# A change to a kernel

A Trainium2 kernel in raw Bass. Each change is traced through the code before it is run; then its result is given, and at the end why.

## The inputs

From the reference program:

~~~python
D_MODEL = 2048
BATCH = 1
SEQ = 256
DEPTH = 2
N_MIXERS = 2
N_A_LAYERS = (DEPTH + 1) // 2
N_B_LAYERS = DEPTH // 2
DA_HEAD_DIM = 128
DA_HEADS = D_MODEL // (2 * DA_HEAD_DIM)
SW_HEAD_DIM = 64
SW_HEADS = D_MODEL // SW_HEAD_DIM
SW_KV_HEADS = SW_HEADS // 8
SW_GROUP = SW_HEADS // SW_KV_HEADS
SW_QKV_WIDTH = (SW_HEADS + 2 * SW_KV_HEADS) * SW_HEAD_DIM
WINDOW = 128
Q_BLOCK = 128
D_FF = 4 * D_MODEL
ROPE_THETA = 10000.0
LN_EPS = 1e-5
ALPHA = (2 * DEPTH) ** 0.25
BETA = (8 * DEPTH) ** -0.25
N_MOD = 6
kernel_name = "hybrid_diffattn_swa_sink_deepnorm_adaln"
_drawn_inputs = setup_inputs
def setup_inputs(seed: int = 0) -> dict:
    key = jax.random.key(seed)
    ks = jax.random.split(key, 24)
    f32 = jnp.float32
    def nrm(k, shape, s):
        return jax.random.normal(k, shape, f32) * s
    D = D_MODEL
    return {
        "x": nrm(ks[0], (BATCH, SEQ, D), 1.0),
        "c": nrm(ks[1], (BATCH, D), 1.0),
        "w_ada": nrm(ks[2], (DEPTH, D, N_MOD * D), 0.2 * D ** -0.5),
        "b_ada": nrm(ks[3], (DEPTH, N_MOD * D), 0.02),
        "ln_mix_g": 1.0 + nrm(ks[4], (DEPTH, D), 0.02),
        "ln_mix_b": nrm(ks[5], (DEPTH, D), 0.02),
        "ln_mlp_g": 1.0 + nrm(ks[6], (DEPTH, D), 0.02),
        "ln_mlp_b": nrm(ks[7], (DEPTH, D), 0.02),
        "w_up": nrm(ks[8], (DEPTH, D, D_FF), D ** -0.5),
        "w_down": nrm(ks[9], (DEPTH, D_FF, D), BETA * D_FF ** -0.5),
        "a_w_qkv": nrm(ks[10], (N_A_LAYERS, D, 3 * D), D ** -0.5),
        "a_w_o": nrm(ks[11], (N_A_LAYERS, D, D), BETA * D ** -0.5),
        "a_lambda_q1": nrm(ks[12], (N_A_LAYERS, DA_HEAD_DIM), 0.1),
        "a_lambda_k1": nrm(ks[13], (N_A_LAYERS, DA_HEAD_DIM), 0.1),
        "a_lambda_q2": nrm(ks[14], (N_A_LAYERS, DA_HEAD_DIM), 0.1),
        "a_lambda_k2": nrm(ks[15], (N_A_LAYERS, DA_HEAD_DIM), 0.1),
        "a_subln_g": 1.0 + nrm(ks[16], (N_A_LAYERS, 2 * DA_HEAD_DIM), 0.02),
        "b_w_qkv": nrm(ks[17], (N_B_LAYERS, D, SW_QKV_WIDTH), D ** -0.5),
        "b_b_qkv": nrm(ks[18], (N_B_LAYERS, SW_QKV_WIDTH), 0.02),
        "b_sinks": nrm(ks[19], (N_B_LAYERS, SW_HEADS), 0.5),
        "b_w_o": nrm(ks[20], (N_B_LAYERS, D, D), BETA * D ** -0.5),
        "b_b_o": nrm(ks[21], (N_B_LAYERS, D), 0.02),
    }
def setup_inputs(seed=0):
    import zlib
    import numpy as np
    out = dict(_drawn_inputs(seed))
    spreads = {}
    factors = {'a_lambda_q2': 3.091,
     'a_lambda_k2': 3.1,
     'a_subln_g': 22.42,
     'b_b_qkv': 7.227,
     'b_sinks': 8.0,
     'b_b_o': 3.819}
    for name, (base, spread) in spreads.items():
        noise = np.random.default_rng([zlib.crc32(name.encode()), seed]).standard_normal(out[name].shape)
        drawn = base * np.exp(spread * noise) if base else spread * noise
        out[name] = __import__('jax').numpy.asarray(drawn.astype(out[name].dtype))
    for name, factor in factors.items():
        out[name] = (out[name] * factor).astype(out[name].dtype)
    return out
~~~

## The kernel

This version passes the check below. Parts that the changes do not touch are left out, as marked.

~~~python
import math
from contextlib import ExitStack
import numpy as np
import concourse.bass as bass
from concourse import mybir
F32 = mybir.dt.float32
F32R = mybir.dt.float32r
BF16 = mybir.dt.bfloat16
ALU = mybir.AluOpType
ACT = mybir.ActivationFunctionType
AX_X = mybir.AxisListType.X
ds = bass.ds
P = 128
D = 2048
S = 256
NT = S // P
DEPTH = 2
KT = D // P
NC = 512
NCH = D // NC
SUB = 8
SPLITS = 4
RAW = 4
DFF = 4 * D
QUARTERS = DFF // D
HA, DHA = 8, 128
HB, DHB, KVB = 32, 64, 4
THETA = 10000.0
EPS = 1e-5
ALPHA = (2 * DEPTH) ** 0.25
LAM_INIT = 0.8 - 0.6 * math.exp(-0.3 * 0)
SCALE_A = DHA ** -0.5
SCALE_B = DHB ** -0.5
# ... lines 34 to 40 stand in the diff
ADA_SLOW = ([0, 2, 4, 6], [0, 2, 4, 6], [0, 1, 2, 4, 6], [0, 2, 4])
class Count:
    def __init__(self):
        self.n = 0
    def at(self, plus=0, times=1, over=1):
        return ((self.n // over) + plus) * times
class State:
    def __init__(self):
        self.block = Count()
        self.ada = Count()
        self.t0 = Count()
        self.t1 = Count()
        self.rope = Count()
        self.up = Count()
        self.bc = [0, 0]
        self.bc_units = [0, 0]
        self.h = 0
        self.affine = 0
        self.steps = 0
def trunk(nc, x_in, c_in, w_ada, b_ada, ln_mix_g, ln_mix_b, ln_mlp_g, ln_mlp_b, w_up, w_down,
          a_w_qkv, a_w_o, a_lambda_q1, a_lambda_k1, a_lambda_q2, a_lambda_k2, a_subln_g,
          b_w_qkv, b_b_qkv, b_sinks, b_w_o, b_b_o, ident_in, mask_in, rope_a_in, rope_b_in, out):
    with ExitStack() as ctx:
# ... lines 64 to 69 left out
        def sem(name):
            return ctx.enter_context(nc.semaphore(name))
        raw = sb("raw", [P, RAW, 4, NC])
        w_hi = sb("w_hi", [P, SPLITS, 2, NC], F32R)
        w_lo = sb("w_lo", [P, SPLITS, 2, NC], F32R)
        h_hi = sb("h_hi", [P, KT, S], F32R)
        h_lo = sb("h_lo", [P, KT, S], F32R)
        f_at = place[0]
        f_hi = sb("f_hi", [P, KT, S], F32R)
        f_lo = sb("f_lo", [P, KT, S], F32R)
# ... lines 80 to 82 left out
        ada_w = sb("ada_w", [P, ADA_SLOTS, ADA_W])
        acc = sb("acc", [P, 2, ADA_W])
        gate = sb("gate", [P, D])
        bc = sb("bc", [P, 2, 2, NC])
        work = sb("work", [P, 3, NT, NC])
        ident = sb("ident", [P, P])
# ... lines 89 to 95 left out
        lnvec = sb("lnvec", [P, 4, DEPTH, KT])
        bvec = sb("bvec", [P, DEPTH * 6 * KT])
        mod = sb("mod", [P, 8 * KT])
        s1 = sb("s1", [P, KT])
        s2 = sb("s2", [P, KT])
        stats = sb("stats", [P, NT, NCH, 6])
        mv = sb("mv", [P, NT, 2])
        rstd = sb("rstd", [P, 4])
        nmr = sb("nmr", [P, NT])
# ... lines 105 to 109 left out
        R, RR, SQ = work[:, 0], work[:, 1], work[:, 2]
# ... lines 111 to 126 left out
        pair = ctx.enter_context(nc.psum_tensor("pair", [P, 2, NT, NC], F32))
        turn = ctx.enter_context(nc.psum_tensor("turn", [P, 2, 2 * NC], F32))
        T = [turn[:, 0].rearrange("p (k s) -> p k s", s=S), turn[:, 1].rearrange("p (k s) -> p k s", s=S)]
        raw_arrived = [sem(f"raw_arrived{i}") for i in range(RAW)]
        hi_ready = sem("hi_ready")
        lo_ready = sem("lo_ready")
        used = sem("used")
        evacuated = sem("evacuated")
        ada_arrived = [sem(f"ada_arrived{i}") for i in range(ADA_SLOTS)]
        ada_added = sem("ada_added")
        t_full = [sem("t0_full"), sem("t1_full")]
        t_free = [sem("t0_free"), sem("t1_free")]
        roped = sem("roped")
# ... lines 140 to 145 stand in the diff
        rstd_ready = sem("rstd_ready")
        nmr_ready = sem("nmr_ready")
        bc_arrived = [sem("bc_arrived0"), sem("bc_arrived1")]
        bc_free = [sem("bc_free0"), sem("bc_free1")]
        step = sem("step")
# ... lines 151 to 158 left out
        x_affine = sem("x_affine")
        stored = sem("stored")
# ... lines 161 to 169 left out
        den_ready = sem("den_ready")
# ... lines 171 to 176 stand in the diff
            if not (isinstance(value, int) and value <= 0):
                eng.wait_ge(s, value)
# ... lines 179 to 185 left out
        block = ctx.enter_context(nc.Block())
        @block.sync
        def _(sp):
# ... lines 189 to 266 left out
            for i in range(5):
                load_block(lambda q: w_rows(b_w_qkv[0], q * 4 * P, i * NC), ADA_EVEN if i else ADA_EVEN[4:], of)
            for j in range(NCH):
# ... lines 270 to 279 stand in the diff
            def split_hi(n):
                b = st.block
                act.wait_ge(raw_arrived[n // 2], b.at(1, 16))
                act.wait_ge(used, b.at(0, SUB) + n + 1)
                act.activation(w_hi[:, n % SPLITS], raw[:, n // 2, 2 * (n % 2):2 * (n % 2) + 2],
                               ACT.Copy).then_inc(hi_ready, 1)
            def block_done(b):
                act.wait_ge(used, (b + 1) * SUB + SPLITS)
            def block_(before=None, later=None, n0=0, n1=SUB, hooks=None):
                for n in range(n0, n1):
                    split_hi(n)
                    if before and n == 1:
                        before(st.block.at(-1), (st.block.n - 1) % 2)
                    if later and n == later[0]:
                        later[1]()
                    if hooks and n in hooks:
                        hooks[n]()
                if n1 == SUB:
                    st.block.n += 1
# ... lines 299 to 322 left out
            def v_copy(j):
                def run(b, pp):
                    block_done(b)
                    act.activation(v_a[:, :, j * NC:(j + 1) * NC], pair[:, pp], ACT.Copy).then_inc(evacuated, 1)
                return run
            def load_bc(slot, *rows):
                wait(act, bc_free[slot], st.bc[slot])
                for i, (row, n) in enumerate(rows):
                    dst = bc[:, slot].rearrange("p a n -> p (a n)")[:, NC * i:NC * i + n]
                    act.dma_start(dst, row.partition_broadcast(P)).then_inc(bc_arrived[slot], 16)
                st.bc[slot] += 1
# ... lines 334 to 369 stand in the diff
            act.activation(lam[:, 2:4], lam[:, 0:2], ACT.Exp).then_inc(silu_e, 1)
# ... lines 371 to 373 left out
            act.activation(bvec[:].rearrange("p (l k) -> p l k", l=DEPTH), turn[:, 0, 2 * P:4 * P].rearrange("p (l k) -> p l k", l=DEPTH)[:, :, 0:6 * KT],
                           ACT.Copy).then_inc(t_free[0], 1)
# ... lines 376 to 382 stand in the diff
                    block_(before=qk_copy, later=(7, turned_copy(qk_t[:, it * 16 + 4 * i:it * 16 + 4 * i + 4])))
            block_(before=v_copy(0), hooks={0: load_gate_bias(0, 2, 0)})
# ... lines 385 to 415 left out
                def hi(u):
                    j, qt = units[u]
                    act.wait_ge(slots["ot"][0], u + 1)
                    for e in range(2):
                        last = act.activation(h_hi[:, 2 * j + e, qt * P:(qt + 1) * P],
                                              turn[:, 1, NC + e * P:NC + (e + 1) * P], ACT.Copy,
                                              scale=gsub[:, e:e + 1])
                    last.then_inc(oh_ready, 1)
# ... lines 424 to 432 left out
            block_(n1=SPLITS)
            attention_a()
# ... lines 435 to 444 stand in the diff
                for it in range(QUARTERS - 1):
                    for i in range(8):
                        block_(before=up_relu if i < 4 else None, later=(4, up_square(i)) if i < 4 else None)
                for i in range(7):
# ... lines 449 to 461 stand in the diff
                return lambda: load_bc(0, (b_b_qkv[0, j * NC:(j + 1) * NC], NC))
            block_(n0=SPLITS, hooks={5: load_affine(2), 6: load_affine(3), 7: load_qkv_bias(0)})
# ... lines 464 to 473 left out
            def attention_b():
# ... lines 475 to 499 left out
                def hi(u):
                    g, qt = units[u]
                    act.wait_ge(slots["ot"][0], 2 * HA + u + 1)
                    act.activation(h_hi[:, 2 * g:2 * g + 2, qt * P:(qt + 1) * P],
                                   turn[:, 1, NC:NC + 2 * P].rearrange("p (e q) -> p e q", e=2),
                                   ACT.Copy).then_inc(oh_ready, 1)
                for i in range(len(units) + 4):
# ... lines 507 to 509 left out
                        exps(i)
# ... lines 511 to 530 stand in the diff
            def link(ins):
                st.steps += 1
                ins.then_inc(step, 1)
                dve.wait_ge(step, st.steps)
            def split_lo(n):
                dve.wait_ge(hi_ready, st.block.at(0, SUB) + n + 1)
                dve.tensor_tensor(w_lo[:, n % SPLITS], raw[:, n // 2, 2 * (n % 2):2 * (n % 2) + 2],
                                  w_hi[:, n % SPLITS].bitcast(F32), ALU.subtract).then_inc(lo_ready, 1)
# ... lines 539 to 550 left out
            def mod_out(layer, part, slot, half):
                def run():
                    dve.wait_ge(t_full[1], st.t1.at(1))
                    dve.tensor_tensor(mod[:, span(slot * KT + half * 8, 8)], turn[:, 1, 0:8],
                                      bvec[:, span(layer * 6 * KT + part * KT + half * 8, 8)],
                                      ALU.add).then_inc(t_free[1], 1)
                    st.t1.n += 1
                return run
            def gate_out(half, slot=None):
                def run():
                    sl = half if slot is None else slot
                    bc_wait(sl, 1)
                    dve.wait_ge(t_full[1], st.t1.at(1))
                    dve.scalar_tensor_tensor(gate[:, half * ADA_W:(half + 1) * ADA_W], turn[:, 1], 1.0,
                                             bc[:, sl].rearrange("p a n -> p (a n)"),
                                             ALU.add, ALU.add).then_inc(t_free[1], 1)
                    st.t1.n += 1
                    dve.wait_ge(t_free[1], st.t1.at())
                    dve.sem_inc(bc_free[sl], 1)
                return run
# ... lines 571 to 573 left out
            def block_done(b):
                dve.wait_ge(used, (b + 1) * SUB + SPLITS)
            def block_(before=None, later=None, n0=0, n1=SUB, ada=(), hooks=None):
                for n in range(n0, n1):
                    split_lo(n)
                    if before and n == 2:
                        before(st.block.at(-1), (st.block.n - 1) % 2)
                    if later and n == 4:
                        later()
                    for m in ada:
                        if m == n:
                            ada_tile()
                    if hooks and n in hooks:
                        hooks[n]()
                if n1 == SUB:
                    st.block.n += 1
            def over_t(row):
                return row.unsqueeze(1).broadcast_to([P, NT, NC])
            def cols(t, j):
                return t[:, :, j * NC:(j + 1) * NC]
# ... lines 594 to 611 left out
            def down_last(j):
                def run(b, pp):
                    down_add(j)(b, pp)
                    dve.wait_ge(evacuated, b + 3)
                    link(dve.tensor_tensor(cols(y, j), cols(y, j), over_t(gate[:, j * NC:(j + 1) * NC]), ALU.mult))
                    dve.wait_ge(x_affine, st.affine)
                    residual(j)
                return run
            def out_a(j):
                def run(b, pp):
                    block_done(b)
                    dve.tensor_tensor(cols(y, j), pair[:, pp], over_t(gate[:, j * NC:(j + 1) * NC]),
                                      ALU.mult).then_inc(evacuated, 1)
                    dve.wait_ge(evacuated, b + 3)
                    residual(j)
                return run
            def out_b(j):
                def run(b, pp):
                    block_done(b)
                    if j % 2 == 0:
                        bc_wait(j // 2, 1)
                    dve.tensor_tensor(cols(y, j), pair[:, pp], over_t(bc[:, j // 2, j % 2]),
                                      ALU.add).then_inc(evacuated, 1)
                    dve.wait_ge(evacuated, b + 3)
                    if j % 2 == 1:
                        dve.sem_inc(bc_free[j // 2], 1)
                    link(dve.tensor_tensor(cols(y, j), cols(y, j), over_t(gate[:, j * NC:(j + 1) * NC]), ALU.mult))
# ... lines 639 to 644 stand in the diff
                wait(dve, roped, st.rope.at())
                dve.tensor_tensor(R, pair[:, pp], over_t(bc[:, 0, 0]), ALU.add).then_inc(evacuated, 1)
# ... lines 647 to 673 stand in the diff
                    if j >= 2:
                        dve.wait_ge(h_ready, st.h + j - 1)
                    for i in range(4):
                        ins = dve.tensor_scalar(chunk(work[:, 1 + j % 2])[:, i], T[j % 2][:, i],
                                                s1[:, 4 * j + i:4 * j + i + 1], shift[:, 4 * j + i:4 * j + i + 1],
                                                ALU.mult, ALU.add)
# ... lines 680 to 686 stand in the diff
                u(1)
                lo(0)
                u(2)
                lo(1)
                u(3)
# ... lines 692 to 707 stand in the diff
            dve.wait_ge(loads, 16 * 9)
# ... lines 709 to 711 left out
            dve.tensor_reduce(lam[:, 0:2], prod, AX_X, ALU.add).then_inc(lam_in, 1)
# ... lines 713 to 723 left out
            dve.wait_ge(t_free[0], 1)
            st.t0.n += 1
            link(dve.tensor_scalar(gsub[:], cvec[:, 32:34], 1.0 - LAM_INIT, None, ALU.mult))
            for it in range(2):
                for half in range(2):
                    for kt in range(KT):
                        ada_tile()
# ... lines 731 to 737 stand in the diff
                    block_(ada=ADA_FAST[i % 2],
                           hooks={6: mod_out(0, it + 3, it + 2, i // 2)} if i % 2 else None)
# ... lines 740 to 788 left out
                st.h += len(units)
# ... lines 790 to 801 stand in the diff
                    for i in range(8):
                        hooks = {6: mod_out(1, it + it // 2, it + 4, i // 4)} if beside and i % 4 == 3 else None
                        block_(before=down_add(i - 4) if i >= 4 else None, later=up_lo(i) if i < 4 else None,
# ... lines 805 to 816 stand in the diff
            block_(before=qkv_bias, ada=ADA_EVEN, hooks={6: gate_out(1, 1)})
# ... lines 818 to 865 left out
            attention_b()
# ... lines 867 to 878 stand in the diff
            def link(ins):
                st.steps += 1
                ins.then_inc(pstep, 1)
                pool.wait_ge(pstep, st.steps)
# ... lines 883 to 890 stand in the diff
                flat = [t[:, :, 0:n * 2 * half].rearrange("p t (h e) -> p t h e", e=half) for t in (R, RR)]
# ... lines 892 to 896 left out
                last = pool.tensor_tensor(by[1][:, :, :, 1], by[0][:, :, :, 0], tab(1, n), ALU.mult)
# ... lines 898 to 903 left out
            for it in range(8):
                last = rotate(it + 3, it + 3, rope_a, 4, DHA // 2, None)
                last.then_inc(rope_step, 1)
                pool.wait_ge(rope_step, it + 1)
                pool.tensor_tensor(RR, RR, SQ, ALU.add).then_inc(roped, 1)
            for u in range(2 * HA):
                sm = small[:, u % 2]
                pool.wait_ge(ssq_ready, u + 1)
                wait(pool, slots["pv"][1], u - 1)
# ... lines 913 to 922 stand in the diff
                last = rotate(48 + i + 3, T0_B + i, rope_b, 8, DHB // 2, None)
                last.then_inc(rope_step, 1)
                done += 1
                pool.wait_ge(rope_step, done)
                pool.tensor_tensor(RR, RR, SQ, ALU.add).then_inc(roped, 1)
            last = rotate(52 + 3, T0_B + 4, rope_b, 4, DHB // 2, None)
            last.then_inc(rope_step, 1)
            pool.wait_ge(rope_step, done + 1)
            pool.wait_ge(y_clear, 2)
            for a in range(2):
                ins = pool.tensor_tensor(kz[:, :, :, a, a * DHB:(a + 1) * DHB],
                                         RR[:, :, 0:KVB * DHB].rearrange("p t (g e) -> p t g e", g=KVB),
# ... lines 935 to 941 stand in the diff
        def _(pe):
            st = State()
            tcount = (st.t0, st.t1)
            def turn_tile(i, src):
                wait(pe, t_free[i], tcount[i].at())
                for k in range(4):
                    for t in range(NT):
                        mm = pe.transpose(T[i][:, k, t * P:(t + 1) * P], src[:, t, k * P:(k + 1) * P], ident[:])
                mm.then_inc(t_full[i], 1)
# ... lines 951 to 961 left out
            def gate_sum():
# ... lines 963 to 968 left out
                mm.then_inc(t_full[1], 1)
                st.ada.n += KT
                st.t1.n += 1
            def turn_up():
                pe.wait_ge(evacuated, st.block.at(-1) + 3)
                turn_tile(0, R)
            def turn_roped():
# ... lines 976 to 985 stand in the diff
                    if needs and n in needs:
                        needs[n]()
                    for k in range(2):
                        kt = 2 * n + k
                        for t in range(NT):
# ... lines 991 to 993 left out
                            mm = pe.matmul(o, lo[:, kt, at], w_hi[:, n % SPLITS, k], start=False,
                                           stop=kt == KT - 1)
# ... lines 996 to 1010 stand in the diff
            pe.wait_ge(vec_in, 16 * 8)
            pe.wait_ge(silu_ready, 1)
            for i in range(4):
                mm = pe.transpose(turn[:, 0, i * P:(i + 1) * P], R[:, 0, i * P:(i + 1) * P], ident[:])
            mm.then_inc(t_full[0], 1)
            st.t0.n += 1
            pe.wait_ge(x_loaded, 16)
            pe.wait_ge(pstep, 1)
# ... lines 1019 to 1025 stand in the diff
                    hooks = {5: turn_roped}
                    if i % 2:
# ... lines 1028 to 1071 left out
            def turn_out(u, total, base):
                pe.wait_ge(slots["pv"][1], total + 1)
                pe.wait_ge(h_ready, base + u)
                for e in range(2):
                    mm = pe.transpose(turn[:, 1, NC + e * P:NC + (e + 1) * P], on_(u)[:, e * P:(e + 1) * P], ident[:])
                mm.then_inc(slots["ot"][0], 1)
            pe.wait_ge(evacuated, st.block.at(2))
            pe.wait_ge(t_free[0], st.t0.at())
            pe.wait_ge(t_free[1], st.t1.at())
            attention_a()
# ... lines 1082 to 1102 stand in the diff
                for it in range(QUARTERS - 1):
# ... lines 1104 to 1113 stand in the diff
                    hooks[4] = gate_sum
                block_(h_hi, h_lo, hooks=hooks)
            pe.wait_ge(kz_ready, 1)
            for a in range(2):
                wait(pe, t_free[0], st.t0.at())
                for k in range(4):
                    for t in range(NT):
                        mm = pe.transpose(T[0][:, k, t * P:(t + 1) * P], kz[:, t, 2 * a + k // 2, k % 2], ident[:])
                mm.then_inc(t_full[0], 1)
                st.t0.n += 1
            def attention_b():
# ... lines 1125 to 1148 left out
                def values(u):
# ... lines 1150 to 1152 left out
                    for h in range(4):
                        for k in range(qt + 1):
                            mm = pe.matmul(turn[:, 1, h * DHB:(h + 1) * DHB], et_b[u % 2][:, h, k * P:(k + 1) * P],
                                           v_b[:, k, (g // 2) * DHB:(g // 2 + 1) * DHB], start=k == 0, stop=k == qt)
                    mm.then_inc(slots["pv"][0], 1)
                for i in range(len(units) + 3):
# ... lines 1159 to 1161 left out
                        turn_e(i - 1)
# ... lines 1163 to 1169 stand in the diff
            pe.wait_ge(vb_ready, 1)
# ... lines 1171 to 1181 stand in the diff
def shape_constants():
    f = np.float32
    i = np.arange(P)
    before = np.where(i[None, :] > i[:, None], f(0), f(MASKED))
# ... lines 1186 to 1190 left out
    return dict(ident=np.eye(P, dtype=f), mask=np.concatenate([before, diagonal], 1).astype(f),
                rope_a=rope(DHA), rope_b=rope(DHB))
# ... lines 1193 to 1208 left out
~~~

## The check

Each version is built for the chip and then run in the instruction-level simulator with its race detector on. The run must end, and the outputs must be finite and agree with the reference within bounds. A version can fail by a data race, a semaphore race, a deadlock, NaN or inf, wrong values, a read of memory that it has not written, or a refusal by the build. The simulator fills memory that was never written with NaN and refuses most reads of bytes that still belong to an earlier tile.

## Change 1, to the kernel above

~~~diff
--- before.py
+++ after.py
@@ -34,7 +34,9 @@
 ADA_W = 1024
 ADA_SLOTS = 4
 MASKED = -1e30
-T0_B = 1 + 3 * 2 + 8 + 4 * QUARTERS
+T0_B = 1 + 2 + 8 + 4 * QUARTERS
+CHUNKS = [(0, 0), (0, 1), (1, 0), (1, 1), (0, 2), (1, 2), (0, 3), (1, 3)]
+HALF = 4
 MOD = {(0, "a"): 0, (0, "m"): 2, (1, "a"): 4, (1, "m"): 6}
 ADA_FAST = ([0, 1, 2, 3, 4, 5, 6, 7, 7], [0, 0, 1, 2, 2, 3, 4])
 ADA_EVEN = [0, 1, 2, 3, 5, 6, 7, 7]
@@ -140,6 +142,10 @@
         rope_step = sem("rope_step")
         f_ready = sem("f_ready")
         h_hi_ready = sem("h_hi_ready")
+        first_half = sem("first_half")
+        last_arrived = sem("last_arrived")
+        chunk_turned = sem("chunk_turned")
+        chunk_scaled = sem("chunk_scaled")
         h_ready = sem("h_ready")
         xn_ready = sem("xn_ready")
         var_ready = sem("var_ready")
@@ -171,6 +177,10 @@
         y_clear = sem("y_clear")
         kz_ready = sem("kz_ready")
         vb_ready = sem("vb_ready")
+        def bank(c):
+            return turn[:, (c % 4) // 2, (c % 2) * NC:(c % 2 + 1) * NC].rearrange("p (k s) -> p k s", s=P)
+        def scaled(c):
+            return work[:, 1 + (c % 4) // 2, c % 2].rearrange("p (k s) -> p k s", s=P)
         def chunk(tile):
             return tile.rearrange("p t n -> p (t n)").rearrange("p (k s) -> p k s", s=S)
         def wait(eng, s, value):
@@ -270,10 +280,11 @@
                 load_block(lambda q: w_rows(b_w_o[0], q * 4 * P, j * NC), ADA_EVEN if j < 3 else ADA_EVEN[:4], of)
             mlp(1)
             out_v = out.rearrange("o (t p) d -> p (o t) d", p=P)
-            for j in range(NCH):
-                sp.wait_ge(x_affine, 3 * NCH + j + 1)
-                sp.dma_start(out_v[:, :, j * NC:(j + 1) * NC], x[:, :, j * NC:(j + 1) * NC]).then_inc(stored, 16)
-            sp.wait_ge(stored, 16 * NCH)
+            for i in range(NT * NCH):
+                t, j = i // NCH, i % NCH
+                sp.wait_ge(x_affine, 3 * NCH + i + 1)
+                sp.dma_start(out_v[:, t, j * NC:(j + 1) * NC], x[:, t, j * NC:(j + 1) * NC]).then_inc(stored, 16)
+            sp.wait_ge(stored, 16 * NT * NCH)
         @block.scalar
         def _(act):
             st = State()
@@ -334,36 +345,59 @@
             def load_gate_bias(layer, part, half):
                 col = part * D + half * ADA_W
                 return lambda: load_bc(half, (b_ada[layer, col:col + ADA_W], ADA_W))
+            def load_last_rows():
+                act.wait_ge(ada_added, ADA_SLOTS + 12 * 2 * KT)
+                for j in range(NCH):
+                    for i, row in enumerate((ln_mlp_g[1], ln_mlp_b[1])):
+                        act.dma_start(ada_w[:, j, i * NC:(i + 1) * NC],
+                                      row[j * NC:(j + 1) * NC].partition_broadcast(P)).then_inc(last_arrived, 16)
             ln_rows = {}
             def load_affine(j):
                 g, b = ln_rows["now"]
                 return lambda: load_bc(j % 2, (g[j * NC:(j + 1) * NC], NC), (b[j * NC:(j + 1) * NC], NC))
-            def norm(site):
-                def xn(j):
-                    if site == 0:
-                        return
-                    for t in range(NT):
-                        act.activation(x[:, t, j * NC:(j + 1) * NC], x[:, t, j * NC:(j + 1) * NC], ACT.Identity,
-                                       bias=nmr[:, t:t + 1], scale=rstd[:, t:t + 1]).then_inc(xn_ready, 1)
+            def norm_first():
                 def hi(j):
                     t = (st.t0, st.t1)[j % 2]
                     act.wait_ge(t_free[j % 2], t.at(1))
                     t.n += 1
                     act.activation(h_hi[:, 4 * j:4 * j + 4], chunk(work[:, 1 + j % 2]),
                                    ACT.Copy).then_inc(h_hi_ready, 1)
-                if site:
-                    act.wait_ge(nmr_ready, site)
-                if site == 4:
-                    for j in range(NCH):
-                        xn(j)
-                    return
-                xn(0)
-                xn(1)
-                xn(2)
-                hi(0)
-                xn(3)
-                for j in (1, 2, 3):
+                for j in range(NCH):
                     hi(j)
+            def xn(t, j):
+                act.activation(x[:, t, j * NC:(j + 1) * NC], x[:, t, j * NC:(j + 1) * NC], ACT.Identity,
+                               bias=nmr[:, t:t + 1], scale=rstd[:, t:t + 1]).then_inc(xn_ready, 1)
+            def norm(site, base):
+                def xn_chunk(c):
+                    xn(*CHUNKS[c])
+                def scale(c):
+                    j = CHUNKS[c][1]
+                    act.wait_ge(chunk_turned, 8 * (site - 1) + c + 1)
+                    wait(act, h_ready, base + c - 3)
+                    for i in range(4):
+                        k = 4 * j + i
+                        ins = act.activation(scaled(c)[:, i], bank(c)[:, i], ACT.Identity,
+                                             bias=s2[:, k:k + 1], scale=s1[:, k:k + 1])
+                    ins.then_inc(chunk_scaled, 1)
+                split_hi(0)
+                split_hi(1)
+                act.wait_ge(nmr_ready, 2 * site - 1)
+                xn_chunk(0)
+                xn_chunk(1)
+                scale(0)
+                split_hi(2)
+                scale(1)
+                act.wait_ge(nmr_ready, 2 * site)
+                xn_chunk(2)
+                split_hi(3)
+                xn_chunk(3)
+                scale(2)
+                xn_chunk(4)
+                scale(3)
+                for c in (5, 6, 7):
+                    xn_chunk(c)
+                    scale(c - 1)
+                scale(7)
             act.wait_ge(vec_in, 16 * 8)
             act.activation(RR[0:KT, 0, 0:P], R[0:KT, 0, 0:P], ACT.Exp, scale=-1.0).then_inc(silu_e, 1)
             act.wait_ge(lam_in, 1)
@@ -376,7 +410,7 @@
             st.t0.n += 1
             st.t1.n += 4
             block_(n1=SPLITS)
-            norm(0)
+            norm_first()
             block_(n0=SPLITS)
             for it in range(2):
                 for i in range(4):
@@ -435,10 +469,8 @@
             block_(n0=SPLITS)
             for j in range(1, NCH):
                 block_()
-            def mlp(layer, site):
-                st.t1.n += (6, 2)[layer]
-                block_(n1=SPLITS)
-                norm(site)
+            def mlp(layer, site, base):
+                norm(site, base)
                 load_affine(0)()
                 load_affine(1)()
                 block_(n0=SPLITS, hooks={5: load_affine(2), 6: load_affine(3)})
@@ -449,13 +481,13 @@
                     hk = {}
                     if i in (0, 2):
                         hk = {0: load_gate_bias(layer, 5, i // 2)}
+                    if layer == 1 and i == 5:
+                        hk = {0: load_last_rows}
                     block_(before=up_relu if i < 4 else None, later=(4, up_square(i)) if i < 4 else None, hooks=hk)
             ln_rows["now"] = (ln_mix_g[0], ln_mix_b[0])
-            mlp(0, 1)
-            st.t1.n += 8
+            mlp(0, 1, 20)
             ln_rows["now"] = (ln_mlp_g[0], ln_mlp_b[0])
-            block_(n1=SPLITS)
-            norm(2)
+            norm(2, 28)
             load_affine(0)()
             load_affine(1)()
             def load_qkv_bias(j):
@@ -511,20 +543,17 @@
                     if 0 <= i - 1 < len(units):
                         turned(i - 1)
             attention_b()
-            st.t1.n += 2
             load_bc(0, (b_b_o[0, 0:2 * NC], 2 * NC))
             load_bc(1, (b_b_o[0, 2 * NC:4 * NC], 2 * NC))
             block_(n0=SPLITS)
             for j in range(1, NCH):
                 block_()
             ln_rows["now"] = (ln_mix_g[1], ln_mix_b[1])
-            mlp(1, 3)
-            ln_rows["now"] = (ln_mlp_g[1], ln_mlp_b[1])
-            load_affine(0)()
-            load_affine(1)()
-            norm(4)
-            load_affine(2)()
-            load_affine(3)()
+            mlp(1, 3, 52)
+            for t in range(NT):
+                act.wait_ge(nmr_ready, 6 + t + 1)
+                for j in range(NCH):
+                    xn(t, j)
         @block.vector
         def _(dve):
             st = State()
@@ -639,6 +668,40 @@
                     dve.wait_ge(x_affine, st.affine)
                     residual(j)
                 return run
+            J = NCH - 1
+            def known_a():
+                link(dve.tensor_scalar(cols(x, J), cols(x, J), ALPHA, None, ALU.mult))
+            def known_b():
+                link(dve.tensor_tensor(cols(y, J), over_t(bc[:, 1, 1]), over_t(gate[:, J * NC:]), ALU.mult))
+                dve.sem_inc(bc_free[1], 1)
+                dve.wait_ge(x_affine, st.affine)
+                link(dve.scalar_tensor_tensor(cols(x, J), cols(x, J), ALPHA, cols(y, J), ALU.mult, ALU.add))
+            def known_mlp():
+                dve.wait_ge(evacuated, st.block.at(-5))
+                link(dve.tensor_tensor(cols(y, J), cols(y, J), over_t(gate[:, J * NC:]), ALU.mult))
+                dve.wait_ge(x_affine, st.affine)
+                link(dve.scalar_tensor_tensor(cols(x, J), cols(x, J), ALPHA, cols(y, J), ALU.mult, ALU.add))
+            def tail(site, t):
+                b = st.block.at(-1)
+                if t == 0:
+                    dve.wait_ge(first_half, site)
+                else:
+                    block_done(b)
+                at = (slice(None), t, slice(J * NC, (J + 1) * NC))
+                ins = dve.tensor_tensor(y[at], pair[:, b % 2, t], gate[:, J * NC:], ALU.mult)
+                if t == 0:
+                    link(ins)
+                else:
+                    ins.then_inc(evacuated, 1)
+                    dve.wait_ge(evacuated, b + 3)
+                link(dve.tensor_tensor(x[at], x[at], y[at], ALU.add))
+                link(dve.bn_stats(stats[:, t, J], x[at]))
+                link(dve.bn_aggr(mv[:, t], stats[:, t].rearrange("p c s -> p (c s)")))
+                dve.tensor_scalar(rstd[:, 2 + t:3 + t], mv[:, t, 1:2], EPS, None, ALU.add).then_inc(var_ready, 1)
+            def shift_mean(site, t):
+                dve.wait_ge(rstd_ready, 2 * site - 1 + t)
+                dve.scalar_tensor_tensor(nmr[:, t:t + 1], mv[:, t, 0:1], -1.0, rstd[:, t:t + 1], ALU.mult,
+                                         ALU.mult).then_inc(nmr_ready, 1)
             def qkv_bias(b, pp):
                 block_done(b)
                 bc_wait(0, 1)
@@ -647,27 +710,9 @@
                 dve.wait_ge(evacuated, b + 3)
                 dve.sem_inc(bc_free[0], 1)
                 st.rope.n += 1
-            def norm(site, layer=0, g=0):
-                k = 2 * site
-                if site == 0:
-                    link(dve.tensor_scalar(s1[:], mod[:, KT:2 * KT], 1.0, None, ALU.add))
-                    shift = mod[:, 0:KT]
-                if 1 <= site <= 3:
-                    scale, shift0 = mod[:, (k + 1) * KT:(k + 2) * KT], mod[:, k * KT:(k + 1) * KT]
-                    link(dve.scalar_tensor_tensor(s1[:], scale, 1.0, lnvec[:, g, layer], ALU.add, ALU.mult))
-                    link(dve.scalar_tensor_tensor(s2[:], scale, 1.0, lnvec[:, g + 1, layer], ALU.add, ALU.mult))
-                    link(dve.tensor_tensor(s2[:], s2[:], shift0, ALU.add))
-                    shift = s2[:]
-                if site:
-                    for t in range(NT):
-                        ins = dve.bn_aggr(mv[:, t], stats[:, t].rearrange("p c s -> p (c s)"))
-                    link(ins)
-                    dve.tensor_scalar(rstd[:, 2:4], mv[:, :, 1], EPS, None, ALU.add).then_inc(var_ready, 1)
-                    dve.wait_ge(rstd_ready, site)
-                    dve.scalar_tensor_tensor(nmr[:], mv[:, :, 0], -1.0, rstd[:, 0:2], ALU.mult,
-                                             ALU.mult).then_inc(nmr_ready, 1)
-                if site == 4:
-                    return
+            def norm_first():
+                link(dve.tensor_scalar(s1[:], mod[:, KT:2 * KT], 1.0, None, ALU.add))
+                shift = mod[:, 0:KT]
                 def u(j):
                     t = (st.t0, st.t1)[j % 2]
                     dve.wait_ge(t_full[j % 2], t.at(1))
@@ -680,7 +725,7 @@
                     ins.then_inc(t_free[j % 2], 1)
                     t.n += 1
                 def lo(j):
-                    dve.wait_ge(h_hi_ready, 4 * site + j + 1)
+                    dve.wait_ge(h_hi_ready, j + 1)
                     dve.tensor_tensor(h_lo[:, 4 * j:4 * j + 4], chunk(work[:, 1 + j % 2]),
                                       h_hi[:, 4 * j:4 * j + 4].bitcast(F32), ALU.subtract).then_inc(h_ready, 1)
                 u(0)
@@ -692,16 +737,49 @@
                 lo(2)
                 lo(3)
                 st.h += 4
+            def coefficients(site, layer, g):
+                k = 2 * site
+                dve.wait_ge(t_free[1], st.t1.at())
+                scale, shift = mod[:, (k + 1) * KT:(k + 2) * KT], mod[:, k * KT:(k + 1) * KT]
+                link(dve.scalar_tensor_tensor(s1[:], scale, 1.0, lnvec[:, g, layer], ALU.add, ALU.mult))
+                link(dve.scalar_tensor_tensor(s2[:], scale, 1.0, lnvec[:, g + 1, layer], ALU.add, ALU.mult))
+                link(dve.tensor_tensor(s2[:], s2[:], shift, ALU.add))
+            def norm(site, layer, g):
+                def split_chunk(c):
+                    t, j = CHUNKS[c]
+                    at = (slice(None), slice(4 * j, 4 * j + 4), slice(t * P, (t + 1) * P))
+                    dve.wait_ge(chunk_scaled, 8 * (site - 1) + c + 1)
+                    link(dve.tensor_copy(h_hi[at], scaled(c)))
+                    dve.tensor_tensor(h_lo[at], scaled(c), h_hi[at].bitcast(F32), ALU.subtract).then_inc(h_ready, 1)
+                coefficients(site, layer, g)
+                tail(site, 0)
+                split_lo(0)
+                shift_mean(site, 0)
+                split_lo(1)
+                tail(site, 1)
+                split_chunk(0)
+                shift_mean(site, 1)
+                split_lo(2)
+                split_chunk(1)
+                split_lo(3)
+                for c in range(2, 8):
+                    split_chunk(c)
+                st.h += 8
             def affine(site, j):
                 def run():
                     bc_wait(j % 2, 2)
-                    dve.wait_ge(xn_ready, 8 * (site - 1) + 2 * j + 2)
                     link(dve.tensor_tensor(cols(x, j), cols(x, j), over_t(bc[:, j % 2, 0]), ALU.mult))
                     dve.tensor_tensor(cols(x, j), cols(x, j), over_t(bc[:, j % 2, 1]), ALU.add).then_inc(x_affine, 1)
                     st.affine += 1
                     dve.wait_ge(x_affine, st.affine)
                     dve.sem_inc(bc_free[j % 2], 1)
                 return run
+            def affine_last(t, j):
+                at = (slice(None), t, slice(j * NC, (j + 1) * NC))
+                dve.wait_ge(last_arrived, 16 * 8)
+                dve.wait_ge(xn_ready, 8 * 3 + 4 * t + j + 1)
+                link(dve.tensor_tensor(x[at], x[at], ada_w[:, j, 0:NC], ALU.mult))
+                dve.tensor_tensor(x[at], x[at], ada_w[:, j, NC:2 * NC], ALU.add).then_inc(x_affine, 1)
             dve.sem_inc(lo_ready, SUB)
             dve.sem_inc(ada_added, ADA_SLOTS)
             dve.sem_inc(evacuated, 2)
@@ -731,7 +809,7 @@
                     mod_out(0, it, it, half)()
             dve.wait_ge(t_free[1], 4)
             block_(n1=2)
-            norm(0)
+            norm_first()
             block_(n0=2)
             for it in range(2):
                 for i in range(4):
@@ -790,12 +868,10 @@
             attention_a()
             block_(n0=3, ada=[max(n, 3) for n in ADA_FAST[1]], hooks={6: gate_out(1)})
             for j in range(1, NCH):
-                block_(before=out_a(j - 1))
-            def mlp(layer, site, g, drain_before):
-                block_(n1=3)
-                drain_before(st.block.at(-1), (st.block.n - 1) % 2)
+                block_(before=out_a(j - 1), hooks={5: known_a} if j == J else None)
+            def mlp(layer, site, g):
                 norm(site, layer, g)
-                block_(n0=3, hooks={4 + j: affine(site, j) for j in range(4)})
+                block_(n0=HALF, hooks={4 + j: affine(site, j) for j in range(4)})
                 dve.wait_ge(y_clear, (1, 3)[layer])
                 beside = layer == 0
                 for it in range(QUARTERS - 1):
@@ -805,12 +881,11 @@
                                ada=ADA_SLOW[i % 4] if beside else (), hooks=hooks)
                 for i in range(7):
                     block_(before=down_last(i - 4) if i >= 4 else None, later=up_lo(i) if i < 4 else None,
-                           ada=ADA_FAST[i % 2] if i < 4 else (), hooks={6: gate_out(i // 2)} if i in (1, 3) else None)
-            mlp(0, 1, 0, out_a(3))
-            block_(n1=3)
-            down_last(3)(st.block.at(-1), (st.block.n - 1) % 2)
+                           ada=ADA_FAST[i % 2] if i < 4 else (),
+                           hooks={6: gate_out(i // 2)} if i in (1, 3) else {5: known_mlp} if i == 6 else None)
+            mlp(0, 1, 0)
             norm(2, 0, 2)
-            block_(n0=3, ada=ADA_EVEN[4:], hooks={4 + j: affine(2, j) for j in range(4)})
+            block_(n0=HALF, ada=ADA_EVEN[4:], hooks={4 + j: affine(2, j) for j in range(4)})
             block_(before=qkv_bias, ada=ADA_EVEN)
             block_(before=qkv_bias, ada=ADA_EVEN, hooks={6: gate_out(0, 1)})
             block_(before=qkv_bias, ada=ADA_EVEN)
@@ -867,12 +942,16 @@
             block_(n0=3, ada=[max(n, 3) for n in ADA_EVEN])
             block_(before=out_b(0), ada=ADA_EVEN, hooks={6: mod_out(1, 4, 7, 0)})
             block_(before=out_b(1), ada=ADA_EVEN)
-            block_(before=out_b(2), ada=ADA_EVEN[:4], hooks={6: mod_out(1, 4, 7, 1)})
-            mlp(1, 3, 0, out_b(3))
-            down_last(3)(st.block.at(-1), (st.block.n - 1) % 2)
-            norm(4)
-            for j in range(NCH):
-                affine(4, j)()
+            block_(before=out_b(2), ada=ADA_EVEN[:4], hooks={5: known_b, 6: mod_out(1, 4, 7, 1)})
+            mlp(1, 3, 0)
+            tail(4, 0)
+            shift_mean(4, 0)
+            affine_last(0, 0)
+            tail(4, 1)
+            affine_last(0, 1)
+            shift_mean(4, 1)
+            for t, j in ((0, 2), (0, 3), (1, 0), (1, 1), (1, 2), (1, 3)):
+                affine_last(t, j)
         @block.gpsimd
         def _(pool):
             st = State()
@@ -883,8 +962,9 @@
             def power(out_, in_, s):
                 pool.tensor_tensor(out_, in_, minus_half[:, 0:in_.shape[-1]], ALU.pow).then_inc(s, 1)
             def site(i):
-                pool.wait_ge(var_ready, i)
-                power(rstd[:, 0:2], rstd[:, 2:4], rstd_ready)
+                for t in range(NT):
+                    pool.wait_ge(var_ready, 2 * i - 1 + t)
+                    power(rstd[:, t:t + 1], rstd[:, 2 + t:3 + t], rstd_ready)
             def rotate(evac, turned, table, n, half, dst):
                 wait(pool, evacuated, evac)
                 wait(pool, t_full[0], turned)
@@ -913,10 +993,10 @@
                 link(pool.tensor_scalar(sm[:, 7, 1:2], sm[:, 4, 0:1], EPS, None, ALU.add))
                 power(sm[:, 7, 0:1], sm[:, 7, 1:2], orstd_ready)
             site(1)
-            pool.wait_ge(h_ready, 24)
+            pool.wait_ge(h_ready, 28)
             pool.memset(y[:], 0.0).then_inc(y_clear, 1)
             site(2)
-            pool.wait_ge(h_ready, 28)
+            pool.wait_ge(h_ready, 36)
             pool.memset(y[:, 1], 0.0).then_inc(y_clear, 1)
             done = 8
             for i in range(4):
@@ -935,7 +1015,7 @@
                                          SQ[:, :, 0:KVB * DHB].rearrange("p t (g e) -> p t g e", g=KVB), ALU.add)
             ins.then_inc(kz_ready, 1)
             site(3)
-            pool.wait_ge(h_ready, 48)
+            pool.wait_ge(h_ready, 60)
             pool.memset(y[:], 0.0).then_inc(y_clear, 1)
             site(4)
         @block.tensor
@@ -976,10 +1056,10 @@
                 pe.wait_ge(roped, st.rope.at(1))
                 turn_tile(0, RR)
                 st.rope.n += 1
-            def block_(hi, lo, hooks=None, needs=None):
+            def block_(hi, lo, hooks=None, needs=None, n0=0, n1=SUB):
                 b = st.block
                 pp = b.n % 2
-                for n in range(SUB):
+                for n in range(n0, n1):
                     pe.wait_ge(lo_ready, b.at(0, SUB) + SUB + n + 1)
                     if n == 0:
                         pe.wait_ge(evacuated, b.at(1))
@@ -996,15 +1076,67 @@
                     mm.then_inc(used, 1)
                     if hooks and n in hooks:
                         hooks[n]()
+                if n1 == SUB:
+                    b.n += 1
+            def half_step(b, hi, lo, n, t):
+                pp = b.n % 2
+                if t == 0:
+                    pe.wait_ge(lo_ready, b.at(0, SUB) + SUB + n + 1)
+                o, at = pair[:, pp, t], slice(t * P, (t + 1) * P)
+                for k in range(2):
+                    kt = 2 * n + k
+                    pe.matmul(o, hi[:, kt, at], w_hi[:, n % SPLITS, k], start=kt == 0, stop=False)
+                    pe.matmul(o, hi[:, kt, at], w_lo[:, n % SPLITS, k], start=False, stop=False)
+                    mm = pe.matmul(o, lo[:, kt, at], w_hi[:, n % SPLITS, k], start=False, stop=kt == KT - 1)
+                if t == 1:
+                    mm.then_inc(used, 1)
+                return mm
+            def block_tail(hi, lo, hooks=None, needs=None):
+                b = st.block
+                block_(hi, lo, needs=needs, n1=HALF)
+                for n in range(HALF, SUB):
+                    mm = half_step(b, hi, lo, n, 0)
+                    if n == SUB - 1:
+                        mm.then_inc(first_half, 1)
+                    if hooks and n in hooks:
+                        hooks[n]()
+                for n in range(HALF, SUB):
+                    half_step(b, hi, lo, n, 1)
                 b.n += 1
+            def turn_chunk(site, c):
+                t, j = CHUNKS[c]
+                pe.wait_ge(xn_ready, 8 * (site - 1) + c + 1)
+                if c >= 4:
+                    pe.wait_ge(chunk_scaled, 8 * (site - 1) + c - 3)
+                for i in range(4):
+                    mm = pe.transpose(bank(c)[:, i], x[:, t, (4 * j + i) * P:(4 * j + i + 1) * P], ident[:])
+                mm.then_inc(chunk_turned, 1)
+            def block_first(site, base):
+                b = st.block
+                pe.wait_ge(t_free[0], st.t0.at())
+                pe.wait_ge(t_free[1], st.t1.at())
+                turn_chunk(site, 0)
+                turn_chunk(site, 1)
+                pe.wait_ge(evacuated, b.at(1))
+                for n in range(HALF):
+                    if n % 2 == 0:
+                        pe.wait_ge(h_ready, base + n // 2 + 1)
+                    half_step(b, h_hi, h_lo, n, 0)
+                    if n >= 2:
+                        turn_chunk(site, n)
+                for n in range(HALF):
+                    if n % 2 == 0:
+                        pe.wait_ge(h_ready, base + n // 2 + 3)
+                    half_step(b, h_hi, h_lo, n, 1)
+                    turn_chunk(site, 4 + n)
+                block_(h_hi, h_lo, n0=HALF,
+                       needs={4: lambda: pe.wait_ge(h_ready, base + 6), 6: lambda: pe.wait_ge(h_ready, base + 8)})
             def h_needs(base, per_subtile=None):
                 if per_subtile:
                     return {n: (lambda n=n: pe.wait_ge(h_ready, base + per_subtile * (n + 1))) for n in range(SUB)}
                 return {2 * j: (lambda j=j: pe.wait_ge(h_ready, base + j + 1)) for j in range(4)}
-            def norm(site):
+            def norm_first():
                 for j in range(NCH):
-                    if site:
-                        pe.wait_ge(xn_ready, 8 * (site - 1) + 2 * j + 2)
                     turn_tile(j % 2, x[:, :, j * NC:(j + 1) * NC])
             pe.sem_inc(used, SPLITS)
             pe.wait_ge(loads, 16 * 9)
@@ -1019,7 +1151,7 @@
             for it in range(2):
                 mod_sum()
                 mod_sum()
-            norm(0)
+            norm_first()
             block_(h_hi, h_lo, needs=h_needs(0))
             for it in range(2):
                 for i in range(4):
@@ -1082,21 +1214,23 @@
             for name in ("s0", "s1", "a0", "a1"):
                 pe.wait_ge(slots[name][1], HA)
             block_(h_hi, h_lo, hooks={4: gate_sum}, needs=h_needs(4, 2))
-            for j in range(1, NCH):
+            for j in range(1, NCH - 1):
                 block_(h_hi, h_lo)
+            block_tail(h_hi, h_lo)
             def f_needs():
                 pe.wait_ge(f_ready, st.up.at())
             def turn_up_count():
                 turn_up()
                 st.up.n += 1
             def mlp(layer, site, base):
-                norm(site)
-                block_(h_hi, h_lo, needs=h_needs(base))
+                block_first(site, base)
                 beside = layer == 0
-                def one(i, hooks):
+                def one(i, hooks, last=False):
                     if i < 4:
                         hooks[1] = turn_up_count
-                    if 3 <= i < 7:
+                    if last and i == 6:
+                        block_tail(f_hi, f_lo)
+                    elif 3 <= i < 7:
                         block_(f_hi, f_lo, hooks, {0: f_needs, 6: f_needs} if i == 3 else None)
                     else:
                         block_(h_hi, h_lo, hooks)
@@ -1104,10 +1238,9 @@
                     for i in range(8):
                         one(i, {4: mod_sum} if beside and i % 4 == 3 else {})
                 for i in range(7):
-                    one(i, {4: gate_sum} if i in (1, 3) else {})
+                    one(i, {4: gate_sum} if i in (1, 3) else {}, last=True)
             mlp(0, 1, 20)
-            norm(2)
-            block_(h_hi, h_lo, needs=h_needs(24))
+            block_first(2, 28)
             for i in range(4):
                 hooks = {5: turn_roped}
                 if i in (1, 3):
@@ -1163,7 +1296,7 @@
                     if 0 <= i - 2 < len(units):
                         values(i - 2)
                     if 0 <= i - 3 < len(units):
-                        turn_out(i - 3, first + i - 3, 28)
+                        turn_out(i - 3, first + i - 3, 36)
             pe.wait_ge(evacuated, st.block.at(2))
             pe.wait_ge(t_free[0], st.t0.at())
             pe.wait_ge(t_free[1], st.t1.at())
@@ -1171,11 +1304,11 @@
             attention_b()
             for name, n in (("s0", 2 * HA), ("s1", 2 * HA), ("a0", 3 * HA)):
                 pe.wait_ge(slots[name][1], n)
-            block_(h_hi, h_lo, needs=h_needs(28, 2))
+            block_(h_hi, h_lo, needs=h_needs(36, 2))
             block_(h_hi, h_lo, hooks={4: mod_sum})
             block_(h_hi, h_lo)
-            block_(h_hi, h_lo, hooks={4: mod_sum})
-            mlp(1, 3, 44)
+            block_tail(h_hi, h_lo, hooks={5: mod_sum})
+            mlp(1, 3, 52)
 _INS = ['x', 'c', 'w_ada', 'b_ada', 'ln_mix_g', 'ln_mix_b', 'ln_mlp_g', 'ln_mlp_b', 'w_up', 'w_down',
         'a_w_qkv', 'a_w_o', 'a_lambda_q1', 'a_lambda_k1', 'a_lambda_q2', 'a_lambda_k2', 'a_subln_g',
         'b_w_qkv', 'b_b_qkv', 'b_sinks', 'b_w_o', 'b_b_o']
~~~

### Trace

1. The diff, hunk by hunk.
- Constants: `T0_B` loses 4; `CHUNKS` and `HALF = 4` are new.
- Semaphores `first_half`, `last_arrived`, `chunk_turned`, `chunk_scaled`. Views `bank(c)` (PSUM `turn`) and `scaled(c)` (`work[:,1]`, `work[:,2]`).
- Sync: eight stores of one row tile each.
- Scalar: `load_last_rows` into `ada_w`; `norm` interleaves `split_hi(0..3)`, `xn` and `scale`.
- Vector: `known_*`, `tail`, `shift_mean`, `coefficients`, `split_chunk`, `affine_last`.
- Pool: `site` per row tile; `h_ready` targets 28, 36, 60.
- Tensor: `half_step`, `block_tail`, `turn_chunk`, `block_first`, new bases.

2. `h_ready` counts. First norm 4, attention A 16 (bases 4 to 20), site 1 adds 8 (28), site 2 adds 8 (36), attention B 16 (52), site 3 adds 8 (60). The bases 20, 28, 52, and Pool's 28, 36, 60, agree. `turn_out(..., 36)` agrees.

3. `T0_B`. Uses of bank group 0 counted in `t0`: one vector transpose, two from `norm_first`, eight rotations, 4·QUARTERS ups give 1+2+8+16. Chunks no longer touch `t_free`. The old 3·2 was three norms of two. The new value agrees.

4. `st.t1` on scalar. It serves only `norm_first`'s `hi`, which increments for j=1 and 3. The deleted additions of 6, 8 and 2 fed later norms' `hi`, which are gone. On vector, `t1.n` is advanced by `norm_first`'s `u`, `mod_out` and `gate_out`; `coefficients` waits `t_free[1] >= st.t1.at()`, its own earlier increments, which covers the `mod` writes. On tensor `block_first` waits both `t_free` at current counts before writing `turn`. In layer 1, is the last turn use done? `mod_sum` at hook n=5 of `block_tail` raises `t1`; vector's `mod_out` sits at n=6 of its block `before=out_b(2)`, which is that fourth block. Its `split_lo(6)` needs `hi_ready`, fed independently. It closes.

5. Block counts. Each `mlp` loses its leading `block_(n1=3)`, replaced by `split_lo(0..3)` in `norm`, then `block_(n0=HALF)`, whose n1 is SUB, incrementing `st.block` once. Scalar: `split_hi(0..3)` then `block_(n0=SPLITS)`. Tensor: `block_first` ends in `block_(n0=HALF)`, which increments. `block_tail` calls `block_` with n1=HALF, no increment, then `b.n += 1`. Equal.

6. `used` and split slots. `split_hi(n)` waits `used >= 8b+n+1`, with 4 seeded, so n=0 of block b needs 8b-3 real uses: subtile n-4 of the previous block. In `block_tail` `half_step(...,1)` is the incrementing one, in the order n=4..7 at t=1 after all t=0. So subtiles 4..7 of `w_hi` are held until the t=1 pass. The t=0 pass for n=7 needs `lo_ready` for 7; slots 0..3 of that block were freed by its first half. No cycle. Scalar's `split_hi(0)` of the next block waits for use of n=4 at t=1, which depends on nothing in the tail.

Scalar then does split 0, 1 before waiting `nmr_ready >= 2*site-1`. Vector: `coefficients`, `tail(site,0)` waits `first_half >= site`, then `split_lo(0)`, `shift_mean`. `split_lo(0)` waits for scalar's `hi_ready`, which arrives without `nmr`. It closes.

7. `first_half` and `block_tail` calls: after attention A (site 1), the layer 0 last down block (site 2), after attention B (site 3), the layer 1 last (site 4). `last and i == 6` occurs only in the i<7 loop. Four sites, in order.

PSUM bank: `pair` [P,2,NT,NC] gives one 2 KiB bank per (pp,t). Vector reads `pair[:, pp, 0]` while PE writes `pair[:, pp, 1]`: different banks. It closes. In `half_step` at t=0, `start=kt==0` with n≥4 is never true; accumulation per bank continues. In `block_first` the first matmul of each t has kt=0, start. Good.

8. `tail(site,1)` waits `block_done(b)`: `used >= (b+1)*8+4`, every use. Then `evacuated` increments once, and `dve.wait_ge(evacuated, b+3)`: seeded 2 plus b+1. `tail` uses `b = st.block.at(-1)`: previous block. For t=0, `pair[:, b%2, 0]` read is linked before evacuated. Good. For site 4, after the loop `st.block` is incremented, so the same.

`known_mlp` waits `evacuated >= st.block.at(-5)`, with y accumulated three times. `down_add` for column 3 of the previous iteration came in the vector stream itself at an i=7 block. At i=6, is `cols(y,3)`'s last add complete? Within block index N (i=6), the prior quarter's i=7 block ran `down_add(3)` evacuating the block before. Its evacuation is for index: current N, the i=7 block is N-7, and the drained is... `before` at i drains block N-1; `down_add(3)` at `i=7` drains the i=6 block, N-8. Its increment is number N-7 plus 2 seeds = N-5. `at(-5)` is N-5. Exact. `gate` half 1 is written by `gate_out(1)` at i=3, whose `t_free[1]` was awaited.

9. `tail` for MLP sites: `y[at] = pair*gate`, overwriting y after `known_mlp` took x*ALPHA + y*gate. The write follows a linked read. `known_a`: x*ALPHA alone; then y = pair*gate. `known_b`: bias row `bc[:,1,1]`*gate. `bc_wait(1)` happened in `out_b(2)`, same block earlier at n==2; known_b runs at 5. Only `out_b(3)` formerly released slot 1; `known_b` now does. The `sem_inc` follows a `link` wait. `out_b(2)` (j even) does not release. Good. Known_a lacks an `x_affine` wait; at site 1 x comes from the load, none earlier. PE's reads of x through `norm_first` ended long before, and the vector engine's `t_full` waits imply it.

For the other sites, x columns 3 after `affine`: vector waits after each. The PE transposed x chunks before; affine overwrites x. The removed `dve.wait_ge(xn_ready, ...)` in `affine` leaves what order? Vector's `split_chunk(7)` waited `chunk_scaled` for all 8, which waits `chunk_turned`, which waits `xn_ready`. Transitive. Good.

10. `turn` bank and `scaled` reuse. `bank(c)` c%4: four banks. c=4 rewrites bank 0: `chunk_scaled >= 8(site-1)+1`, chunk 0 scaled. Good. `scaled(c)`: shape `work[:,1+(c%4)//2, c%2]`, NC=512 as 4×128. Scale c waits `h_ready >= base+c-3`: for c=4, base+1, chunk 0 split. Good. For c<4, work[1..2] (RR, SQ) previous users: c=0 waits base-3, weak. Who last used RR/SQ? In MLP, R is u for `up_relu`, and `up_square`/`up_lo` appear to use work; left out. Their last at i<4 of the last quarter; PE's `f_ready` and the following down blocks, and scalar's nmr wait, follow vector's later work. For site 1 and 3, attention use precedes. `residual` may use work, on the vector engine, before `tail`. Ordered through `nmr_ready`: vector's shift_mean after, though completion of unlinked vector ops is not stated; the final bn ops in `residual` write stats.

11. Stats visibility: does `residual(j)` link its bn_stats before `bn_aggr`? Formerly norm's `bn_aggr` followed residual(3) directly and passed, and now later work intervenes. `residual` lines are left out.

12. `mv`, `rstd`, `nmr` reuse. `tail` writes `mv[:,t]` linked, `rstd[:,2+t]` signals `var_ready`. Pool: waits 2i-1+t, power on column t, `rstd_ready`. `shift_mean` waits 2·site-1+t. Then `nmr_ready` 2·site-1+t; scalar waits 2·site-1 and 2·site; at site 4, 6+t+1 = 7, 8. Match. Does Pool overwrite `rstd[:,t]` while scalar's old `xn` reads? Those reads are proven done by `chunk_turned`.

Is Pool's `site(2)` reached late? `wait h_ready 28`, then memset y, then `var_ready` 3. `site(4)` after y_clear; fine. Memset of y after h_ready 28: the site's `tail(1)` reads of y are linked. Good. `h_ready` at 36: memset y[:,1] likewise.

13. Deadlock trial of `norm`. PE: chunks 0, 1 need xn 1, 2. Scalar: nmr(0), xn0, xn1, scale0 (turned 1), split_hi(2), scale1, wait nmr(1). Vector: shift_mean 0, split_lo(1), tail 1, split_chunk(0), shift_mean 1, split_lo(2), split_chunk(1), split_lo(3). Tail 1 needs PE's `used`, before. `split_hi(2)` needs `used` of subtile 6 of the tail. Good. Scalar then xn2, split_hi(3), xn3, scale2 (turned 3), xn4, scale3, xn5, scale4...
PE: evacuated `b.at(1)`: needs block b-2 evacuated, done. n=0: h_ready base+1, n=1, n=2: base+2, lo_ready 2, then turn_chunk 2, needing xn 3; n=3: lo_ready 3, needing split_lo(3), then turn_chunk(3). Vector reaches split_lo(3) after split_chunk(1); scalar's split_hi(3) follows xn2 and nmr(1). Does scalar need turned 3 before split_hi(3)? No. Second pass n=0: h_ready base+3, chunk 2 = (1,0). Chunk order: 0:(0,0), 1:(0,1), 2:(1,0), 3:(1,1). Kt of n=0,1 are 0..3 = j 0; n=2,3 j=1. Matches. turn_chunk(4): scaled 0; xn 5, scalar issues xn4 before scale3. scale4 needs turned 5, PE turn 4 after n=0. turn_chunk(5) after n=1: xn 6, scalar xn5 before scale4. scale2 and scale3 need only turns 2, 3. n=2 needs h_ready base+4: scale3. turn 6 needs xn 7: xn6 precedes scale5; fine. Tail: needs n=4 h_ready base+6, chunks 4 (0,2), 5 (1,2); n=6 base+8. Good.

h_hi in these chunks is rewritten at t=0, j=0: who still reads? At site 1, out-projection (h_hi) t=0 and t=1 in the tail block: `split_chunk(0)` follows `tail(site,1)`, all uses done. Good. Bank race: `turn_chunk` writes banks while scalar reads others: c+1's bank differs from c's. Turn_chunk(2) is bank 2, distinct.

14. h_hi is F32R written by vector's `tensor_copy`; legal as `w_lo` subtract output is. `raw`: unaffected. `x_affine` numbering: affines 4 per site times 3 = 12, then 8: sync waits 13..20. `affine_last` order: (0,0),(0,1),(0,2),(0,3),(1,0).. = i order. Increment order on the vector FIFO. Good. `xn` at site 4: order t·4+j, wait 24+4t+j+1. Good.
Deadlock: affine_last(0,1) after tail(4,1): fine; scalar at t=1 waits nmr 8 after its four.

15. `load_last_rows`: waits `ada_added >= 4+12·2·16 = 388`. Total units 2 layers·6 parts·2 halves·16 = 384, plus seed 4. Those are vector adds over all tiles, so ada_w is free. By i=5 of the last quarter, are all ada tiles taken? Gate at layer 1's `ADA_FAST` i<4: 9+7+9+7=32. Vector's additions precede i=5, no cycle. But `layer == 1 and i == 5`: the enclosing loop is the last i<7 loop. Data: 4 slots × 1024 = g, b. 8 DMAs of 16 = 128; `last_arrived >= 128` only full. Good. gate reads acc, not ada_w.

16. `bc`: removed `load_affine` at site 4; the final site's slots unneeded. `load_bc` waits `bc_free` counts: slot 0 per gate biases, consistent as each load has its release. `known_b` releases slot 1 before `load_affine(1)`.
`known_b` also runs `x_affine` wait at st.affine=8, done. `y` there: col 3 of y was used in attention (memset y[:,1], so y is a scratch); `out_b(0)` writes other y columns already, and PE's attention waits are past.

17. Semaphore race check: `first_half`, single incrementer (PE). `h_ready` by vector only. `used`: `half_step` keeps single increments in n order. `xn_ready` scalar only.

18. Weighing. Every count and handshake traced agrees; lines of `residual`, `up_square` and attention tails stay unseen. The riskiest access is `split_chunk` writing `h_hi` while out-projection could read it, closed by `block_done(b)` in `tail(site, 1)`. The forecast is a pass.

Verdict before the run: it passes the check (chance of passing: 77 in 100).

### Result

The version passed the check. It also gave the right result on a Trainium2 chip.

## Why change 1 passed

A near version failed with a data race:

~~~text
RaceCondition: Single-core race (core 0)
READ(mod_74) without proper synchronization with prior op WRITE(mod_74) which is DVE instruction #1292, but this READ is only synchronized with DVE instructions through #1290.
Prior Instruction I-7719 : DVE TensorTensor wait:S[t1_full]>=24 out=[dt.float32@mod_74_set+120:[[128, 128], [1, 8]]] in=[dt.float32@turn_set+1024:[[2048, 128], [1, 8]], dt.float32@bvec_73_set+168:[[192, 128], [1, 8]]] op=AluOpType.add  update:S[t1_free]++1
[cut]
~~~

From that version to this one:

~~~diff
--- before.py
+++ after.py
@@ -740,4 +740,5 @@
             def coefficients(site, layer, g):
                 k = 2 * site
+                dve.wait_ge(t_free[1], st.t1.at())
                 scale, shift = mod[:, (k + 1) * KT:(k + 2) * KT], mod[:, k * KT:(k + 1) * KT]
                 link(dve.scalar_tensor_tensor(s1[:], scale, 1.0, lnvec[:, g, layer], ALU.add, ALU.mult))
~~~

The place most easily broken is the read of `mod` in `coefficients`. The old `norm` at site 3 ran only after `out_b(3)`. Its `dve.wait_ge(evacuated, b+3)` and linked operations came after `mod_out(1, 4, 7, 1)` on the vector queue. The change moves the known part into `known_b` at hook 5, ahead of `mod_out` at hook 6, and calls `coefficients` before `tail`. Only `split_lo(7)` then stands between the write and the read, and it waits on `hi_ready`, which says nothing of `mod_out`.

The near version shows this. The message names a DVE write of 8 columns at `mod` offset 120, which is 7·16+8: slot 7, half 1, of `mod_out(1, 4, 7, 1)`. Site 3 has k = 6, so `scale` reads columns 112 to 127. The message says the reader knows DVE only through #1290, while the write is #1292; the reader itself is cut off, likely the first `scalar_tensor_tensor`.

The added `dve.wait_ge(t_free[1], st.t1.at())` waits for the increment that same write carries: it waited `t1_full` at 24, so the count is 24.

The rule is in the Vector engine page: a same-engine read after write needs a semaphore. That page also measured one intervening DVE operation as enough, so harm on a chip is not settled; no chip run of the near version is shown.

The trace in hindsight. The forecast was right. Step 4 decided it: `coefficients` waits `t_free[1] >= st.t1.at()`, "which covers the `mod` writes". The near version confirms that this line carries weight. One detail is false: step 11 says that the old `bn_aggr` followed `residual(3)` directly, but at sites 1 to 3 the three linked operations on `s1` and `s2` stood between them; the outcome does not rest on it. The closing step names another access, `h_hi` in `split_chunk`, as riskiest; `block_done(b)` does close that one, but the near version broke on `mod`.

Steps 10 and 11 left doubts on unseen lines: the last users of RR and SQ, and whether `residual` links its `bn_stats` before the `bn_aggr` in `tail`. The simulator found no race on either in this run. Recounted: `known_mlp` N-5, `load_last_rows` 4+384 = 388, `x_affine` 13 to 20, bases 20, 28 and 52 all stand.

To carry over. When a change moves a drain or linked operation away from between a vector write and a later vector read, check that an explicit drain still stands between them, or that the reader still waits on a semaphore that the write itself, or a later vector compute instruction, increments, as `t_free[1]` does for `mod` here.
